# A change to a kernel

A Trainium2 kernel in raw Bass. Each change is traced through the code before it is run; then its result is given, and at the end why.

## The inputs

From the reference program:

~~~python
D_MODEL = 1024
BATCH = 1
SEQ = 1024
DEPTH = 2
DEC_BATCH = 8
DEC_SEQ = 4
PAST_LEN = 8192
PAGE_SIZE = 128
N_EVEN = (DEPTH + 1) // 2
N_ODD = DEPTH // 2
GLA_HEADS = 4
GLA_V_WIDTH = D_MODEL // 2
GLA_DV = GLA_V_WIDTH // GLA_HEADS
GLA_DK = GLA_DV // 2
GLA_K_WIDTH = GLA_HEADS * GLA_DK
GLA_RANK = 16
GLA_TAU = 16.0
GLA_CHUNK = 16
S5_WIDTH = D_MODEL - GLA_V_WIDTH
S5_GROUP = 16
S5_GROUPS = S5_WIDTH // S5_GROUP
S5_STATE = 64
LRU_WIDTH = D_MODEL
LRU_BLOCKS = 8
LRU_BLOCK = LRU_WIDTH // LRU_BLOCKS
LRU_C = 8.0
CONV_WIDTH = 4
D_FF = 4 * D_MODEL
NORM_EPS = 1e-6
EVEN_IN_WIDTH = 2 * GLA_K_WIDTH + 2 * GLA_V_WIDTH + GLA_RANK + S5_WIDTH
kernel_name = 'hybrid_gla_s5_rglru_step'
~~~

The reference program's inputs, by name, type and shape:

~~~text
x_prompt: float32 [1, 1024, 1024]
x_sample: float32 [8, 4, 1024]
state_gla: float32 [1, 8, 4, 64, 128]
state_s5_re: float32 [1, 8, 32, 64]
state_s5_im: float32 [1, 8, 32, 64]
state_lru: float32 [1, 8, 1024]
state_conv: float32 [1, 8, 3, 1024]
norm_mix_even: float32 [1, 1024]
w_in_even: float32 [1, 1024, 2064]
gla_w_a2: float32 [1, 16, 256]
gla_b_a2: float32 [1, 256]
gla_norm: float32 [1, 512]
s5_a_re: float32 [1, 32, 64]
s5_a_im: float32 [1, 32, 64]
s5_log_dt: float32 [1, 32]
s5_b_re: float32 [1, 32, 64, 16]
s5_b_im: float32 [1, 32, 64, 16]
s5_c_re: float32 [1, 32, 16, 64]
s5_c_im: float32 [1, 32, 16, 64]
s5_d: float32 [1, 32, 16]
s5_w_glu: float32 [1, 512, 512]
s5_b_glu: float32 [1, 512]
w_out_even: float32 [1, 1024, 1024]
norm_mix_odd: float32 [1, 1024]
w_in_odd: float32 [1, 1024, 2048]
conv_w: float32 [1, 4, 1024]
conv_b: float32 [1, 1024]
lru_w_r: float32 [1, 8, 128, 128]
lru_b_r: float32 [1, 1024]
lru_w_i: float32 [1, 8, 128, 128]
lru_b_i: float32 [1, 1024]
lru_lam: float32 [1, 1024]
w_out_odd: float32 [1, 1024, 1024]
norm_mlp: float32 [2, 1024]
w_up: float32 [2, 1024, 4096]
w_down: float32 [2, 4096, 1024]
norm_final: float32 [1024]
~~~

## The kernel

This version passes the check below. Parts that the changes do not touch are left out, as marked.

~~~python
from contextlib import ExitStack
import concourse.bass as bass
from concourse import mybir
F32 = mybir.dt.float32
F32R = mybir.dt.float32r
ALU = mybir.AluOpType
ACT = mybir.ActivationFunctionType
P = 128
D = 1024
KT = D // P
SEQ = 1024
NB, NS = 8, 4
T = SEQ + NB * NS
CH = 352
NCH = T // CH
FT = 4 * D // P
# ... lines 17 to 37 left out
        self.eng, self.sem, self.n, self.var, self.per = eng, sem, 0, None, 0
# ... lines 39 to 45 left out
    def link(self, ins):
        self.run(ins)
        self.wait()
    def loop(self, var, per):
        self.var, self.per, self.first = var, per, self.n
# ... lines 51 to 53 left out
def index(names):
    return {name: n for n, name in enumerate(names)}
HG = FT // 2
# ... lines 57 to 68 left out
ORDER = (6, 7, 4, 5, 2, 3, 0, 1)
# ... lines 70 to 81 left out
XW = CH
UNIT = 512
RING, SPARE, NRING = (3, 0, 1), 2, 6
F0, F1 = 1, 0
UP_MARKS, DOWN_MARKS = 11, KT
X_PARTS = 36
STEP_MARKS, STEP_EVS, STEP_UNITS = UP_MARKS + DOWN_MARKS, 6 + KT, 12
AFTER = {"u0": 2, "u1": 3, "u2": 5, "u3": 6, "u4": 7, "u5": 8, "u6": 9, "u7": 11,
         "d0": 13, "d1": 15, "d2": 17, "d3": 19}
LAST_MARK = UP_MARKS + STEP_MARKS * (HG - 1)
LAST_EV = 6 + STEP_EVS * (HG - 1)
LAST_UNIT = 8 + STEP_UNITS * (HG - 1)
X_ORDER = (ORDER, tuple(range(KT)))
X_ROWS = ((4, 5, 6, 7, 2, 3, 0, 1), tuple(range(KT)))
# ... lines 96 to 117 left out
GC = 128
NGC = SEQ // GC
BL = 16
NBL = GC // BL
# ... lines 122 to 125 left out
def trunk_kernel(nc, x_t, w_stream, w_mlp, par_d, par5_d, cst_d, w_a2, w_ri, st_gla, odd_lru, odd_conv,
# ... lines 127 to 133 left out
    with ExitStack() as ctx:
        def sem(name):
            return ctx.enter_context(nc.semaphore(name))
        def sb(stack, name, shape, dt=F32):
            return stack.enter_context(nc.sbuf_tensor(name, shape, dt))
# ... lines 139 to 151 left out
        WR = sb(ctx, "WR", [P, RAW, 1024])
        WH = sb(ctx, "WH", [P, SLOTS, 1024], F32R)
# ... lines 154 to 157 left out
        TT = sb(ctx, "TT", [P, 4, T])
# ... lines 159 to 205 left out
                S = sb(gla, "S", [P, 2, P])
# ... lines 207 to 209 left out
        X = sb(ctx, "X", [P, KT, T])
        RS = sb(ctx, "RS", [P, T])
        with ExitStack() as area:
            HH = sb(area, "HH", [P, 4, T], F32R)
            HL = sb(area, "HL", [P, 4, T], F32R)
# ... lines 215 to 223 left out
        acc = ctx.enter_context(nc.psum_tensor("acc", [P, 2, NCH, 512], F32))
# ... lines 225 to 230 left out
        XS = LA[:, 0, :]
# ... lines 232 to 256 left out
        w_hi, w_ready, v_free = sem("w_hi"), sem("w_ready"), sem("v_free")
# ... lines 258 to 268 left out
        y_ready = sem("y_ready")
        xh_done, xl_done = sem("xh_done"), sem("xl_done")
        mark = [sem("mark0"), sem("mark1")]
        evict = [sem("evict0"), sem("evict1")]
# ... lines 273 to 279 stand in the diff
        ur_done, xa_ready, wo_ready = sem("ur_done"), sem("xa_ready"), sem("wo_ready")
        st_ready, z_done = sem("st_ready"), sem("z_done")
        s5_done, s5_read = sem("s5_done"), sem("s5_read")
        g_silu = sem("g_silu")
# ... lines 284 to 291 left out
        sm_done, smc_ready, smk_ready = sem("sm_done"), sem("smc_ready"), sem("smk_ready")
# ... lines 293 to 299 left out
        def p_col(name, n):
            return par[:, PAR[name][0] + n:PAR[name][0] + n + 1]
# ... lines 302 to 309 left out
        def cols_of(c):
            return slice(c * CH, (c + 1) * CH)
# ... lines 312 to 314 left out
        def read_wait(eng, name):
            t = ACC[name]
            eng.wait_ge(acc_read[t % 2], t // 2 + 1)
# ... lines 318 to 331 left out
        def xs(layer, name, i, part):
# ... lines 333 to 339 left out
            row = X_ROWS[layer][n // 3]
            return (XH, XL)[part][:, row, n % 3 * XW:(n % 3 + 1) * XW]
        def x_temp(name, i):
            n = 3 * i + ("c3", "c2", "c4").index(name)
            return HB[:, 4 * (n // 6):4 * (n // 6) + 2, :].rearrange("p a b -> p (a b)")[:, n % 6 * XW:(n % 6 + 1) * XW]
        def ring(w, u):
            at = u % NRING % 2 * UNIT
            return w[:, RING[u % NRING // 2], at:at + UNIT]
        W_A11, W_A12 = WR[:, F0, 0:UNIT], WR[:, F0, UNIT:2 * UNIT]
        W_A21, W_A22 = WR[:, F1, 0:UNIT], WR[:, F1, UNIT:2 * UNIT]
        W_SUM = cst[:, :]
# ... lines 351 to 353 left out
        SN = [TT[:, 2, n * XW:(n + 1) * XW] for n in range(3)]
        def down_bank(m):
            return acc[:, (m + 1) % 2, :, 0:CH]
# ... lines 357 to 376 left out
        def _(sp):
# ... lines 378 to 454 left out
            for u in range(UNITS):
# ... lines 456 to 462 left out
                sp.dma_start(xz_scr[ORDER[u // 3]][:, cols_of(u % 3)], XS[:, cols_of(u % 3)]).then_inc(xz_out[u % 2], 16)
# ... lines 464 to 475 left out
            for i, k in enumerate(ORDER):
# ... lines 477 to 481 left out
                sp.dma_start(X[:, k, :], xz_scr[k]).then_inc(x_in[k], 16)
# ... lines 483 to 485 left out
            def load_mlp(layer):
                def load(slot, n, units):
                    sp.wait_ge(u_ready[layer], units)
                    sp.dma_start(WR[:, slot, :], w_mlp[layer, n]).then_inc(raw_in[layer][slot], 16)
                last = STREAM["eo3"] if layer == 0 else STREAM[f"outo{KT - 1}"]
                for slot, tile in ((F0, last - 1), (F1, last)):
                    split_wait(sp, tile)
                    sp.dma_start(WR[:, slot, :], w_mlp[layer, 1 - slot]).then_inc(raw_in[layer][slot], 16)
# ... lines 494 to 506 left out
            sp.wait_ge(u_ready[0], LAST_UNIT + 4)
# ... lines 508 to 512 left out
            for c in range(NCH):
                for k in range(0, KT, 2):
                    sp.wait_ge(y_ready, c * KT + k + 2)
                    sp.dma_start(y_t.rearrange("k p t -> p k t")[:, k:k + 2, cols_of(c)], X[:, k:k + 2, cols_of(c)])\
# ... lines 517 to 520 left out
        def _(pool):
            for n in range(POOL_LOADS):
                if n == STREAM["eo1"]:
                    done_wait(pool, "glu3")
                    pool.memset(QM[1][:, :], 0.0).then_inc(qm_zero, 1)
# ... lines 526 to 576 stand in the diff
                    pool.wait_ge(fin_add, m - 1)
                total = TT[:, 3, cols_of(0)]
                pool.tensor_tensor(total, total, TT[:, (m - 1) % 3, cols_of(0)], ALU.add).then_inc(fin_add, 1)
        @block.tensor
        def _(pe):
            def mm(out, lhs, rhs, start, stop):
                return pe.matmul(out, lhs, rhs, start=start, stop=stop)
# ... lines 584 to 587 left out
            def product(t, slots, cols, ops, nk=KT, xn=None, ks=None, free=False, beside=None, passes=PASSES):
                ks = ks or range(nk)
                for at, k in enumerate(ks):
                    if xn is not None:
                        pe.wait_ge(xl_done, xn + at + 1)
# ... lines 593 to 721 left out
            def values(tiles, beside=None):
                n = STREAM["v0"]
                for j in tiles:
# ... lines 725 to 727 left out
                    for b in range(3):
# ... lines 729 to 733 left out
                        at = (3 * j + b) * GC
# ... lines 735 to 783 left out
            def gla_front(it):
# ... lines 785 to 794 left out
                for i in range(NBL):
                    at, keys = (c * NBL + i) * 2 * BL, (i + 1) * BL
# ... lines 797 to 844 left out
            def sample_outputs(p):
# ... lines 846 to 849 left out
                for e in range(2):
                    h, at = 2 * p + e, p * 64 + e * 32
# ... lines 852 to 921 left out
            for j in range(2, KT):
# ... lines 923 to 925 left out
                product(t, lambda k: n % SLOTS, lambda k: (j % 2) * 512 + k * P, XOPS, ks=(2, 3, 0, 1) if last else range(4),
                        free=last)
# ... lines 928 to 931 left out
            def mlp(layer, r):
                def segment(out, unit, name, start, stop, chain=False, wait=False):
                    for i in range(4):
                        if wait:
                            pe.wait_ge(xs_ready, X_PARTS * layer + X_COUNT[layer][name, i])
# ... lines 937 to 940 left out
                    last.then_inc(mark[layer], 1)
                def up(u0, units, evs, snaps, first=False):
                    def ready(j):
                        pe.wait_ge(u_ready[layer], units + (j + 1))
                    ready(0)
                    if not first:
                        pe.wait_ge(evict[layer], evs - 1)
                    segment(B_CHAIN, u0, "b11", True, False, True, wait=first)
                    if first:
                        read_wait(pe, "oute6" if layer == 0 else "outo6")
                        read_wait(pe, "oute7" if layer == 0 else "outo7")
                    segment(B_F0, u0, "p1", True, False, wait=first)
                    ready(1)
                    pe.wait_ge(snap, 3 * HG * layer + snaps + 1)
                    segment(B_CHAIN, u0 + 1, "t1", False, False, True, wait=first)
# ... lines 956 to 958 left out
                    segment(B_P24, u0 + 2, "b21", True, True, wait=first)
                    segment(B_F0, u0 + 2, "p2", False, True, wait=first)
                    ready(3)
                    pe.wait_ge(snap, 3 * HG * layer + snaps + 2)
                    segment(B_CHAIN, u0 + 3, "t2", False, False, True, wait=first)
                    ready(4)
                    segment(B_P3, u0 + 4, "b22", True, True, wait=first)
                    ready(5)
                    pe.wait_ge(snap, 3 * HG * layer + snaps + 3)
                    segment(B_CHAIN, u0 + 5, "t3", False, True, True, wait=first)
                    ready(6)
                    if not first:
                        pe.wait_ge(evict[layer], evs)
                    segment(B_F1, u0 + 6, "p1", True, False)
                    ready(7)
                    pe.wait_ge(evict[layer], evs + 1)
                    segment(B_P24, u0 + 7, "n4", True, True, wait=first)
                    segment(B_F1, u0 + 7, "p2", False, True)
# ... lines 977 to 983 stand in the diff
                            pe.wait_ge(u_ready[layer], units + (m // 2 + 1))
                        pe.wait_ge(evict[layer], evs(m))
# ... lines 986 to 992 stand in the diff
                    pe.wait_ge(fin_add, SSQ_N)
                    mm(ms[:, 0, 0:CH], ones[:, :], TT[:, 3, cols_of(0)], True, True).then_inc(sum_done, 1)
                def add_square(q):
                    c, m = q // KT, q % KT
# ... lines 997 to 999 left out
                    mm(ms[:, c % 2, 0:CH], ones[:, :], TT[:, m % 4, cols_of(c)], m == 0, m == KT - 1)\
                        .then_inc(sum_done if m == KT - 1 else fin_used, 1)
                def last_down(u0):
                    pe.wait_ge(u_ready[layer], LAST_UNIT + 4)
                    pe.wait_ge(h_ready, FT * layer + FT)
                    for c in range(NCH):
                        for m in range(KT):
                            q = c * KT + m
                            b = q % 6
                            if q in (0, 3):
                                pe.wait_ge(evict[layer], LAST_EV - (q == 0))
                            if q >= 6:
# ... lines 1012 to 1018 stand in the diff
                                first_sum()
                            if q >= KT + 4:
                                add_square(q - 4)
                    for q in range(NCH * KT - 4, NCH * KT):
# ... lines 1023 to 1025 left out
                else:
                    pe.wait_ge(sum_read, 6)
                up(0, 0, 0, 0, True)
                with pe.Fori(0, HG - 1) as i:
                    units, evs = i * STEP_UNITS + 8, i * STEP_EVS + 6
# ... lines 1031 to 1037 stand in the diff
            def gate_of(n, r):
                name = "ri"[r]
                t = ACC[f"{name}{n}"]
                if r == 0:
                    pe.wait_ge(conv_done, n + 1)
                    pe.wait_ge(wri_in[n % 2], 16 * (n // 2 + 1))
                claim(t)
                for c in range(NCH):
                    last = mm(acc[:, t % 2, c, 0:CH], WRI[:, n % 2, r, :], HB[:, n, c * CH:(c + 1) * CH], True, True)
                last.then_inc(acc_done[t % 2], 1)
            pe.wait_ge(evict[0], LAST_EV + KT - 1)
            project("xb0", "xb0", xn=SPLIT["norm2"])
            pe.wait_ge(evict[0], LAST_EV + KT)
# ... lines 1051 to 1069 left out
        G_NORM = ["g_mix_even", "g_mlp0", "g_mix_odd", "g_mlp1", "g_final"]
        @block.scalar
        def _(act):
            def first_hi(k):
                act.wait_ge(x_in[k], 16)
                act.activation(XH[:, k, :], X0[:, k, :], ACT.Identity, scale=p_col(G_NORM[0], k)).then_inc(xh_done, 1)
# ... lines 1076 to 1078 left out
            def first_root():
# ... lines 1080 to 1085 left out
                act.activation(cut(RS0), bank(t), ACT.Ln, bias=few[:, 0:1], scale=1.0 / D).then_inc(acc_read[t % 2], 1)
                read_wait(act, "norm0")
                act.activation(RS0, RS0, ACT.Exp, scale=-0.5).then_inc(rs_done, 1)
                act.wait_ge(col_read, 1)
                act.activation(rs_col[:, 0:NGC], rs_col[:, 0:NGC], ACT.Exp, scale=-0.5)
                act.activation(rs_col[0:32, NGC:NGC + 1], rs_col[0:32, NGC:NGC + 1], ACT.Exp, scale=-0.5).then_inc(col_read, 1)
            def hi(n, loads=0):
# ... lines 1093 to 1096 left out
                act.activation(WH[:, n % SLOTS, :], WR[:, n % RAW, :], ACT.Copy).then_inc(w_hi, 1)
# ... lines 1098 to 1104 left out
            def square(r, i, k):
                if i >= 4:
                    act.wait_ge(ssq_add, SSQ_N * (r - 1) + i - 3)
                act.activation(TT[:, (i - 1) % 3 if i else 3, :], X[:, k, :], ACT.Square).then_inc(sq_done, 1)
            def unit_hi(layer, u, source):
# ... lines 1110 to 1112 left out
                act.activation(out, source, ACT.Copy).then_inc(u_hi[layer], 1)
            def up_hi(layer, j, u, free, raws, sums):
                if free is not None:
                    act.wait_ge(mark[layer], free)
                if j in (0, 2):
                    act.wait_ge(raw_in[layer][F0], raws)
                elif j in (6, 7):
                    act.wait_ge(raw_in[layer][F1], raws)
                else:
                    act.wait_ge(u_sum, 4 * HG * layer + sums + {1: 1, 3: 2, 4: 3, 5: 4}[j])
                unit_hi(layer, u, up_source(j))
            def down_hi(layer, j, u, free, raws):
                act.wait_ge(mark[layer], free)
                for f in (F0, F1):
                    act.wait_ge(raw_in[layer][f], raws)
                unit_hi(layer, u, down_source(j))
            def x_split(r):
                layer = r // 2
                order = X_ORDER[layer]
                def free_row(n):
                    q = n // 3
                    if layer == 0 and q < 4:
                        return
                    if q == KT - 1:
                        done_wait(act, "oute7" if layer == 0 else "outo7")
                    else:
                        act.wait_ge(x_free, q - 3 if layer == 0 else 3 + KT - 1 + q + 1)
                def plain(name, i, k, c):
                    if name != "b11":
                        free_row(X_SLOT[name, i])
                    act.activation(xs(layer, name, i, 0), X[:, k, c * XW:(c + 1) * XW], ACT.Identity, scale=p_col(G_NORM[r], k))\
                       .then_inc(xs_hi, 1)
                def b11(i):
                    plain("b11", i, order[i], 0)
                def t1(i):
                    act.wait_ge(xs_temp, KT * layer + i + 1)
                    act.activation(xs(layer, "t1", i, 0), x_temp("c3", i), ACT.Identity, scale=p_col(G_NORM[r], order[i]))\
# ... lines 1150 to 1155 stand in the diff
                def sum_of(name, i):
                    act.wait_ge(xs_temp, KT * layer + 4 + i + 1)
                    free_row(X_SLOT[name, i])
                    temp = x_temp({"t2": "c2", "t3": "c3"}[name], i)
# ... lines 1160 to 1166 stand in the diff
                act.wait_ge(mark[layer], after)
                act.activation(SN[n], B_CHAIN, ACT.Copy).then_inc(snap, 1)
# ... lines 1169 to 1175 stand in the diff
                else:
                    act.wait_ge(xl_done, SPLIT["mix"] + KT)
                for j in range(KT):
                    read_wait(act, f"oute{j}" if layer == 0 else f"outo{j}")
                    if j < 4:
                        b11(j)
                        if layer == 0:
# ... lines 1183 to 1188 stand in the diff
                        at = 2 * (1, 3, 5).index(j) if layer == 0 else 2 * (j - 4)
                        up_hi(layer, at, at, None, 16, 0)
                        up_hi(layer, at + 1, at + 1, None, 16, 0)
                    if layer == 1 and j == KT - 2:
                        for i in range(4):
                            p1(i)
                        for i in range(3):
                            outer(i)
                        sum_of("t2", 0)
                        sum_of("t2", 1)
                    if layer == 0 and j >= 4:
                        for i in {4: (0,), 5: (1,), 6: (2,), 7: ()}[j]:
                            outer(i)
                        if j == KT - 2:
                            sum_of("t2", 0)
                            sum_of("t2", 1)
                act.wait_ge(ssq_add, SSQ_N * (r - 1) + 6)
                snapshot(layer, 0, 1)
                outer(3)
                sum_of("t2", 2)
                sum_of("t2", 3)
                for i in range(4):
                    b22(i)
                snapshot(layer, 1, 3)
                for i in range(4):
                    sum_of("t3", i)
                up_hi(layer, 6, 6, 2, 16, 0)
                up_hi(layer, 7, 7, 3, 16, 0)
# ... lines 1217 to 1222 stand in the diff
                    act.activation(xs(layer, "n4", i, 0), x_temp("c4", i), ACT.Copy).then_inc(xs_hi, 1)
            def residual(r):
                def x_hi(i, k):
                    act.activation(XH[:, k, :], X[:, k, :], ACT.Identity, scale=p_col(G_NORM[r], k)).then_inc(xh_done, 1)
                for m in range(KT):
                    act.wait_ge(evict[0], LAST_EV + m + 1)
                    if m == 0:
                        act.wait_ge(h_ready, FT)
                    x_hi(m, m)
                    square(r, m, m)
                    if m == 4:
                        act.wait_ge(mark[0], LAST_MARK + 4)
                        hi(POOL_LOADS + 1)
                act.wait_ge(mark[0], LAST_MARK + KT)
# ... lines 1237 to 1243 left out
                act.activation(RS[:, :], RS[:, :], ACT.Exp, scale=-0.5).then_inc(rs_ready, 1)
            def last_norm():
                def root(c):
                    act.wait_ge(sum_done, 9 + c + 1)
                    row = RS[:, cols_of(c)]
                    act.activation(row, ms[:, c % 2, 0:CH], ACT.Ln, bias=few[:, 0:1], scale=1.0 / D).then_inc(sum_read, 1)
                    act.wait_ge(sum_read, 9 + c + 1)
                    act.activation(row, row, ACT.Exp, scale=-0.5).then_inc(rs_ready, 1)
                act.wait_ge(h_ready, FT + FT)
                for c in range(NCH):
                    for m in range(KT):
# ... lines 1255 to 1260 left out
                        row = m % 4 if c else (m - 1) % 3 if m else 3
                        act.activation(TT[:, row, cols_of(c)], X[:, m, cols_of(c)], ACT.Square).then_inc(fin_sq, 1)
# ... lines 1263 to 1265 left out
            def read_ab(q):
                s5_done_wait(act, f"ab{q}t")
                act.activation(WIN[:, :, :, :].rearrange("p r g n -> p r (g n)"), ms[:, :, :], ACT.Copy).then_inc(s5_read, 1)
# ... lines 1269 to 1271 left out
                act.activation(T7[:, :].rearrange("p (c g) -> p g c", g=GQ), ms[:, 0, 0:P].rearrange("p (g c) -> p g c", g=GQ), ACT.Copy).then_inc(s5_read, 1)
# ... lines 1273 to 1279 left out
            def read_cd_back(q):
                flat = VV(q).rearrange("p r q n -> p (r q n)")
                s5_done_wait(act, f"cd{q}b")
                act.activation(flat[:, 6 * YW:8 * YW], ms[:, 0, 0:2 * YW], ACT.Copy).then_inc(s5_read, 1)
# ... lines 1284 to 1286 left out
            def read_ef(q, halves=(0, 1)):
                for half in halves:
# ... lines 1289 to 1291 left out
                    act.activation(G[:, 4 * half * YW:4 * (half + 1) * YW].rearrange("p (j e n) -> p e j n", e=2, n=YW),
                                   ms[:, :, 0:2 * YW].rearrange("p e (j n) -> p e j n", n=YW), ACT.Copy).then_inc(s5_read, 1)
# ... lines 1294 to 1454 left out
            def read_kt(it):
# ... lines 1456 to 1458 left out
                act.activation(KTR[:, it % 2, :], ms[:, 0, 0:P], ACT.Copy).then_inc(kt_ready, 1)
            for m in range(4):
                t = ACC[f"glu{m}"]
                done_wait(act, f"glu{m}")
                act.activation(bank(t), bank(t), ACT.Sigmoid, bias=p_col("b_glu", m)).then_inc(glu_sig, 1)
                if m == 3:
                    read_kt(0)
                read_wait(act, f"glu{m}")
                act.activation(XH[:, 4 + m, :], ZS[m], ACT.Copy).then_inc(xh_done, 1)
# ... lines 1468 to 1473 left out
            for it in range(2 * NGC):
# ... lines 1475 to 1479 left out
                act.activation(K[:, p, c * GC:(c + 1) * GC], glb[:, GLB[2 + b], GC:2 * GC], ACT.Copy).then_inc(o_read, 1)
# ... lines 1481 to 1492 left out
            act.activation(K[:, :, SEQ:T], four[:, :, 1, :], ACT.Copy).then_inc(so_read, 1)
# ... lines 1494 to 1498 left out
            def head_hi(h):
                act.wait_ge(gg_done, h + 1)
                act.activation(XH[:, h, :], (Q, K)[h % 2][:, h // 2, :], ACT.Copy).then_inc(xh_done, 1)
            for first in (0, 2):
                for h in (first, first + 1):
                    t = ACC[f"head{h}"]
                    done_wait(act, f"head{h}")
                    act.activation(cut(TT[:, h % 2, :]), bank(t), ACT.Ln, bias=few[:, 0:1], scale=1.0 / P)\
                       .then_inc(acc_read[t % 2], 1)
                for h in (first, first + 1):
                    read_wait(act, f"head{h}")
                    act.activation(TT[:, h % 2, :], TT[:, h % 2, :], ACT.Exp, scale=-0.5).then_inc(head_rs, 1)
                if first == 0:
# ... lines 1512 to 1515 left out
            head_hi(3)
            act.wait_ge(ez_done, UNITS)
            hi(STREAM["eo3"])
            def mlp(layer):
# ... lines 1520 to 1529 stand in the diff
                        rounded(u, i * 2 + (u + 1), m)
                    snapshot(layer, 0, m + 1, e)
                    up_hi(layer, 5, 13, m, None, i * 4 + 4)
                    up_hi(layer, 6, 14, m + AFTER["u0"], i * 32 + 32, None)
                    snapshot(layer, 1, m + 3)
                    up_hi(layer, 7, 15, m + AFTER["u1"], i * 32 + 32, None)
                    snapshot(layer, 2, m + 6)
# ... lines 1537 to 1539 left out
                    squared(0, i * 2 + 3)
# ... lines 1541 to 1543 left out
                            up_hi(layer, j, 20 + j, m + AFTER[after], i * 32 + 64, i * 4 + 8)
                        elif j < 4:
                            down_hi(layer, j, 20 + j, m + AFTER[after], i * 32 + 64)
                    following(0, "u6")
                    squared(1, i * 2 + 4)
# ... lines 1549 to 1569 stand in the diff
                act.activation(spt[:, :], spt[:, :], ACT.Exp).then_inc(act_step, 1)
                act.wait_ge(act_step, 3)
                act.activation(spt[:, :], spt[:, :], ACT.Ln, bias=1.0).then_inc(lam_act, 1)
            def load_ri(n):
                act.dma_start(WRI[:, n % 2, :, :], w_ri[n]).then_inc(wri_in[n % 2], 16)
# ... lines 1575 to 1582 left out
            def decays_of(n):
# ... lines 1584 to 1588 left out
                read_wait(act, f"r{n}")
                if n:
                    act.wait_ge(states_done, n)
                act.activation(TT[:, 3, :], TT[:, 0, :], ACT.Tanh, scale=sp4[:, n:n + 1]).then_inc(gates_done, 1)
                act.activation(TT[:, 2, :], TT[:, 0, :], ACT.Exp, scale=sp8[:, n:n + 1]).then_inc(gates_done, 1)
                act.wait_ge(gates_done, 3 * n + 1)
                act.activation(TT[:, 3, :], TT[:, 3, :], ACT.Sqrt).then_inc(gates_done, 1)
            def inputs_of(n):
                t = ACC[f"i{n}"]
                done_wait(act, f"i{n}")
                act.activation(cut(TT[:, 1, :]), bank(t), ACT.Sigmoid, bias=p_col("b_i", n)).then_inc(acc_read[t % 2], 1)
            def gelu_gate(m):
                read_wait(act, f"gate{m}")
                act.activation(TT[:, 0, :], TT[:, 0, :], ACT.Gelu_apprx_tanh).then_inc(gelu_done, 1)
            def mix_hi(k):
                act.wait_ge(hb_ready, k + 1)
                act.activation(XH[:, k, :], HB[:, k, :], ACT.Copy).then_inc(xh_done, 1)
            for n in range(2):
                read_wait(act, f"xb{n}")
                hi(STREAM[f"xb{n}"] + SLOTS)
            act.wait_ge(lam_dve, 2)
            for n in range(KT - 1):
# ... lines 1611 to 1617 left out
                if n < KT - 2:
                    read_wait(act, f"xb{n + 2}")
# ... lines 1620 to 1630 left out
            read_wait(act, f"r{n}")
            act.activation(TT[:, 3, :], XP[:, 0:T], ACT.Tanh, scale=sp4[:, n:n + 1]).then_inc(gates_done, 1)
            free_hi(0)
            act.activation(TT[:, 2, :], XP[:, 0:T], ACT.Exp, scale=sp8[:, n:n + 1]).then_inc(gates_done, 1)
# ... lines 1635 to 1650 left out
        def _(dve):
            step = Chain(dve, dve_step)
            link = step.link
            def tt(out, a, b, op):
                return dve.tensor_tensor(out, a, b, op)
# ... lines 1656 to 1816 left out
            def build_angles(q):
# ... lines 1818 to 1822 left out
                count = over(c_("count").unsqueeze(1), shape)
# ... lines 1824 to 2051 left out
            def z_add(u):
                bank = z_bank(u)
                row = XS[:, cols_of(u % 3)]
# ... lines 2055 to 2086 left out
            dve.wait_ge(sm_done, 1)
# ... lines 2088 to 2090 left out
            for p in range(2):
                tt(KX[0:32, p, 0:NB * P].rearrange("p (s n) -> p s n", s=NB),
                   over(ms[0:32, 0, p * P:(p + 1) * P].unsqueeze(1), [32, NB, P]),
                   over(c_("bmask")[0:32, :].unsqueeze(2), [32, NB, P]), ALU.mult).then_inc(smk_ready, 1)
# ... lines 2095 to 2107 left out
            def head_gate(h):
# ... lines 2109 to 2111 left out
                stt(o, o, p_col("g_head", h), TT[:, 2 + h % 2, :], ALU.mult, ALU.mult).then_inc(head_g, 1)
# ... lines 2113 to 2138 left out
            def add_to_residual(m, t, per5=0, before=None):
                dve.wait_ge(acc_done[t % 2], per5 + (t // 2 + 1))
                if before is not None:
                    dve.wait_ge(acc_read[t % 2], before)
                tt(cut(X[:, m, :]), cut(X[:, m, :]), bank(t), ALU.add).then_inc(acc_read[t % 2], 1)
# ... lines 2144 to 2148 left out
            def unit_lo(layer, u, count, source):
                dve.wait_ge(u_hi[layer], count)
                out, high = ring(WL, u), ring(WH, u).bitcast(F32)
                if len(source.shape) == 3:
                    out, high = (x.rearrange("p (f c) -> p f c", f=2) for x in (out, high))
# ... lines 2154 to 2159 stand in the diff
                def lo(name, i, source, gain=None):
                    dve.wait_ge(xs_hi, X_PARTS * layer + X_COUNT[layer][name, i])
                    out, high = xs(layer, name, i, 1), xs(layer, name, i, 0).bitcast(F32)
                    if gain is None:
                        ins = tt(out, source, high, ALU.subtract)
                    else:
                        ins = stt(out, source, gain, high, ALU.mult, ALU.subtract)
                    ins.then_inc(xs_ready, 1)
                def x(i, c):
                    return X[:, order[i], c * XW:(c + 1) * XW]
                def g(i):
# ... lines 2171 to 2177 stand in the diff
                def b11(i):
                    lo("b11", i, x(i, 0), g(i))
                def p1(i):
                    lo("p1", i, x(i, 2), g(i))
                def t1(i):
                    lo("t1", i, x_temp("c3", i), g(i))
                def outer(i):
                    lo("b21", i, x(i + 4, 0), g(i + 4))
                    lo("p2", i, x(i + 4, 2), g(i + 4))
                def sum_of(name, i):
                    lo(name, i, x_temp({"t2": "c2", "t3": "c3", "n4": "c4"}[name], i))
                def b22(i):
                    lo("b22", i, x(i + 4, 1), g(i + 4))
                return b11, p1, t1, temps, outer, sum_of, b22
            def residual_mlp(r):
                layer = r // 2
                order = X_ORDER[layer]
                b11, p1, t1, temps, outer, sum_of, b22 = x_rests(r)
                if layer == 0:
                    dve.wait_ge(s_out, 16)
                    dve.wait_ge(ss_out, 32)
                for j in range(KT):
                    name = f"oute{j}" if layer == 0 else f"outo{j}"
                    if layer == 0:
# ... lines 2202 to 2222 stand in the diff
                        for i in range(3):
                            outer(i)
                    if layer == 0 and 4 <= j < KT - 1:
                        outer(j - 4)
                sum_of("t2", 0)
                sum_of("t2", 1)
                outer(3)
                sum_of("t2", 2)
                sum_of("t2", 3)
                for i in range(4):
                    b22(i)
                for i in range(4):
                    sum_of("t3", i)
            def residual(r):
# ... lines 2237 to 2240 left out
                dve.wait_ge(evict[0], LAST_EV)
                for m in range(KT):
                    dve.wait_ge(mark[0], LAST_MARK + m + 1)
                    tt(cut(X[:, m, :]), cut(X[:, m, :]), down_bank(m), ALU.add).then_inc(evict[0], 1)
# ... lines 2245 to 2255 left out
            def mlp(layer):
                s0, s1, s2 = SN
                t0, t1 = TT[:, 0, :], TT[:, 1, :]
# ... lines 2259 to 2262 left out
                def c11(m, e, n):
                    dve.wait_ge(snap, 3 * HG * layer + n + 1)
                    dve.wait_ge(mark[layer], m + 4)
                    tt(t0[:, chunk[0]], s0, B_P24, ALU.add).then_inc(evict[layer], 1)
                def f0(m):
                    dve.wait_ge(mark[layer], m + 5)
                    relu(t0[:, chunk[2]], B_F0, chunk[2]).then_inc(evict[layer], 1)
                def c12(m, e, n):
                    dve.wait_ge(snap, 3 * HG * layer + n + 3)
                    dve.wait_ge(mark[layer], m + 7)
                    tt(t0[:, chunk[1]], s2, B_P3, ALU.add).then_inc(evict[layer], 1)
                    dve.wait_ge(evict[layer], e + 3)
                    relu(t0[:, 0:2 * XW], t0[:, 0:2 * XW], slice(0, 2 * XW)).then_inc(t_ready, 1)
                def p5(n):
                    dve.wait_ge(snap, 3 * HG * layer + n + 2)
                    link(tt(s1, s1, s0, ALU.subtract))
                def c22(m):
                    dve.wait_ge(mark[layer], m + 8)
                    tt(t1[:, chunk[0]], B_CHAIN, s1, ALU.subtract)
                    relu(t1[:, chunk[1]], B_CHAIN, chunk[1]).then_inc(evict[layer], 1)
                def c21(m, e):
                    dve.wait_ge(mark[layer], m + 10)
                    dve.wait_ge(evict[layer], e + 4)
                    tt(t1[:, chunk[0]], t1[:, chunk[0]], B_P24, ALU.add).then_inc(evict[layer], 1)
                def f1(m, e):
                    dve.wait_ge(mark[layer], m + 11)
# ... lines 2289 to 2297 stand in the diff
                    for x in range(2):
                        hidden_lo(x, i * 2 + (x + 1))
                    up_lo(layer, 6, 14, u + 7)
                    up_lo(layer, 7, 15, u + 8)
                    dve.wait_ge(h_ready, FT * layer + (i * 2 + 2))
# ... lines 2303 to 2306 left out
                    c12(m, e, n)
# ... lines 2308 to 2313 left out
                    def following(j):
                        if not last:
                            up_lo(layer, j, 20 + j, u + (13 + j))
                        elif j < 4:
                            unit_lo(layer, 20 + j, u + (13 + j), down_source(j))
# ... lines 2319 to 2335 stand in the diff
                up_lo(layer, 7, 7, 8)
                dve.wait_ge(ssq_add, SSQ_N * r)
                c11(0, 0, 0)
                dve.wait_ge(rs_ready, 1 + 2 * layer)
                f0(0)
# ... lines 2341 to 2362 stand in the diff
                def scale(c, k):
                    row = X[:, k, cols_of(c)]
                    stt(row, row, p_col("g_final", k), RS[:, cols_of(c)], ALU.mult, ALU.mult).then_inc(y_ready, 1)
                dve.wait_ge(evict[1], LAST_EV)
                for c in range(NCH):
                    for m in range(KT):
# ... lines 2369 to 2371 left out
                        tt(X[:, m, cols_of(c)], X[:, m, cols_of(c)], acc[:, 1 - b // 3, b % 3, 0:CH], ALU.add)\
# ... lines 2373 to 2380 left out
            def lam():
                link(dve.tensor_scalar(spt[:, :], par[:, PAR["lam"][0]:PAR["lam"][1]], 0.0, None, ALU.min))
                stt(spt[:, :], spt[:, :], 2.0, par[:, PAR["lam"][0]:PAR["lam"][1]], ALU.mult, ALU.subtract).then_inc(lam_dve, 1)
# ... lines 2384 to 2394 left out
            def take_xb(n):
# ... lines 2396 to 2404 left out
                read_wait(dve, f"xb{n}")
# ... lines 2406 to 2420 left out
            def recur(n):
                dve.wait_ge(gates_done, 3 * n + 3)
                link(stt(TT[:, 3, :], TT[:, 2, :], 1.0, TT[:, 3, :], ALU.add, ALU.mult))
                read_wait(dve, f"i{n}")
# ... lines 2425 to 2482 left out
def tiles(w, m):
    k = w.shape[0] // P
    return w.reshape(k, P, m, P).transpose(2, 1, 0, 3).reshape(m, P, k * P)
def kernel(**inputs):
# ... lines 2487 to 2500 left out
    def mlp_tiles(layer):
        up = tiles(x["w_up"][layer], FT)
        up = up.reshape(FT, P, KT, P)[:, :, list(X_ORDER[layer])].reshape(FT, P, KT * P)
        down = x["w_down"][layer].reshape(FT, P, D)
        order = [up[0:4]]
# ... lines 2506 to 2572 left out
~~~

## The check

Each version is built for the chip and then run in the instruction-level simulator with its race detector on. The run must end, and the outputs must be finite and agree with the reference within bounds. A version can fail by a data race, a semaphore race, a deadlock, NaN or inf, wrong values, a read of memory that it has not written, or a refusal by the build. The simulator fills memory that was never written with NaN and refuses most reads of bytes that still belong to an earlier tile. The race detector takes semaphore waits and drains, with what follows from them, as order. Queue order serves between TensorE's matmuls and transposes, except in the row-tile case below; on another engine it does not order a compute instruction's write after an earlier compute instruction's read, whatever the distance. It also counts as data races, when nothing orders them, two engines on one PSUM bank and 32-partition quadrant, reads included; two matmuls from different row tiles of one tiling mode into one bank and quadrant; and two Pool instructions in which different Q7 cores both read or both write the same 16 partitions, the cores being counted from each operand's start partition. A wait on an engine's compute instruction covers its earlier compute instructions. Most reads of SBUF or PSUM bytes last written under another tensor's name are refused, padding included.

## Change 1, to the kernel above

~~~diff
--- before.py
+++ after.py
@@ -273,7 +273,7 @@
         snap, u_sum = sem("snap"), sem("u_sum")
         raw_in = [[sem("raw_in00"), sem("raw_in01")], [sem("raw_in10"), sem("raw_in11")]]
         u_hi, u_ready = [sem("u_hi0"), sem("u_hi1")], [sem("u_ready0"), sem("u_ready1")]
-        xs_temp, xs_hi, xs_ready = sem("xs_temp"), sem("xs_hi"), sem("xs_ready")
+        xs_scaled, xs_temp, xs_hi, xs_ready = sem("xs_scaled"), sem("xs_temp"), sem("xs_hi"), sem("xs_ready")
         t_ready, h_sq, h_hi, h_ready = sem("t_ready"), sem("h_sq"), sem("h_hi"), sem("h_ready")
         prep_act, prep_dve, const_ready = sem("prep_act"), sem("prep_dve"), sem("const_ready")
         angle_ready, pt_ready = sem("angle_ready"), sem("pt_ready")
@@ -526,51 +526,6 @@
                 if n >= RAW:
                     split_wait(pool, n - RAW)
                 pool.dma_start(WR[:, n % RAW, :], w_stream[n]).then_inc(w_first[n % RAW], 16)
-            def weight_sums(layer):
-                def s1(raws):
-                    pool.wait_ge(raw_in[layer][F1], raws)
-                    pool.tensor_tensor(W_SUM, W_A21, W_A22, ALU.add).then_inc(u_sum, 1)
-                def s2(units):
-                    pool.wait_ge(u_ready[layer], units + 2)
-                    pool.tensor_tensor(W_SUM, W_SUM, W_A11, ALU.subtract).then_inc(u_sum, 1)
-                def s4(units):
-                    pool.wait_ge(u_ready[layer], units + 4)
-                    pool.tensor_tensor(W_SUM, W_A12, W_SUM, ALU.subtract).then_inc(u_sum, 1)
-                def s3(count):
-                    pool.wait_ge(u_sum, count)
-                    pool.tensor_tensor(W_A11, W_A11, W_A21, ALU.subtract).then_inc(u_sum, 1)
-                def sums(units, earlier, raws, count):
-                    pool.wait_ge(u_ready[layer], earlier)
-                    s1(raws)
-                    s2(units)
-                    s4(units)
-                    s3(count)
-                def first(r):
-                    at = (1, 3, 5) if layer == 0 else (4, 5, 6)
-                    for j in range(KT - 1):
-                        if j < 4:
-                            k = X_ORDER[layer][j]
-                            read_wait(pool, f"oute{j}" if layer == 0 else f"outo{j}")
-                            pool.tensor_tensor(x_temp("c3", j), X[:, k, XW:2 * XW], X[:, k, 0:XW], ALU.subtract)\
-                                .then_inc(xs_temp, 1)
-                        if j == at[0]:
-                            s1(16)
-                        if j == at[1]:
-                            s2(0)
-                        if j == at[2]:
-                            s4(0)
-                            s3(4 * HG * layer + 3)
-                if layer == 0:
-                    pool.wait_ge(smk_ready, 2)
-                    pool.wait_ge(sm_done, 1)
-                else:
-                    pool.wait_ge(u_ready[0], LAST_UNIT + 4)
-                first(2 * layer + 1)
-                sums(8, 8, 32, 4 * HG * layer + 7)
-                with pool.Fori(0, HG - 2) as i:
-                    sums(i * STEP_UNITS + 20, i * STEP_UNITS + 20, i * 32 + 64, i * 4 + (4 * HG * layer + 11))
-            weight_sums(0)
-            weight_sums(1)
             for m in range(1, KT):
                 pool.wait_ge(fin_sq, m + 1)
                 if m > 1:
@@ -977,7 +932,7 @@
                 def down_weight(w, u0, m, k):
                     at = (1 - k) * 2 * P + m % 2 * P
                     return ring(w, u0 + m // 2)[:, at:at + P]
-                def down(u0, units, evs, hiddens):
+                def down(u0, units, evs, hiddens, row=0):
                     pe.wait_ge(h_ready, FT * layer + hiddens)
                     for m in range(KT):
                         if m % 2 == 0:
@@ -986,7 +941,7 @@
                         for k in range(2):
                             for c in range(NCH):
                                 for i, (w, h) in enumerate(((WH, HH), (WH, HL), (WL, HH))):
-                                    last = mm(down_bank(m)[:, c, :], down_weight(w, u0, m, k), h[:, k, cols_of(c)],
+                                    last = mm(down_bank(m)[:, c, :], down_weight(w, u0, m, k), h[:, row + k, cols_of(c)],
                                               k == 0 and i == 0, k == 1 and i == 2)
                         last.then_inc(mark[layer], 1)
                 def first_sum():
@@ -1012,7 +967,7 @@
                                 pe.wait_ge(fin_read, q - 5)
                             for k in range(2):
                                 for i, (w, h) in enumerate(((WH, HH), (WH, HL), (WL, HH))):
-                                    last = mm(acc[:, 1 - b // 3, b % 3, 0:CH], down_weight(w, u0, m, k), h[:, k, cols_of(c)],
+                                    last = mm(acc[:, 1 - b // 3, b % 3, 0:CH], down_weight(w, u0, m, k), h[:, 2 + k, cols_of(c)],
                                               k == 0 and i == 0, k == 1 and i == 2)
                             last.then_inc(fin_done, 1)
                             if q == KT + 3:
@@ -1031,7 +986,7 @@
                     up(8, units, evs, i * 3 + 3)
                     down(16, units + 8, lambda m: evs + (3 if m == 0 else 6 if m == 1 else 5 + m), i * 2 + 2)
                 if layer == 0:
-                    down(LAST_UNIT, LAST_UNIT, lambda m: LAST_EV + (-1 if m == 0 else 0 if m == 1 else m - 1), FT)
+                    down(LAST_UNIT, LAST_UNIT, lambda m: LAST_EV + (-1 if m == 0 else 0 if m == 1 else m - 1), FT, 2)
                 else:
                     last_down(LAST_UNIT)
             mlp(0, 1)
@@ -1150,6 +1105,9 @@
                        .then_inc(xs_hi, 1)
                 def p1(i):
                     plain("p1", i, order[i], 2)
+                def scaled(i):
+                    act.activation(x_temp("c4", i), X[:, order[i], XW:2 * XW], ACT.Identity, scale=p_col(G_NORM[r], order[i]))\
+                       .then_inc(xs_scaled, 1)
                 def outer(i):
                     plain("b21", i, order[i + 4], 0)
                     plain("p2", i, order[i + 4], 2)
@@ -1160,7 +1118,7 @@
                     act.activation(xs(layer, name, i, 0), temp, ACT.Copy).then_inc(xs_hi, 1)
                 def b22(i):
                     plain("b22", i, order[i + 4], 1)
-                return b11, p1, t1, outer, sum_of, b22
+                return b11, p1, t1, scaled, outer, sum_of, b22
             def snapshot(layer, n, after, free=None):
                 if free is not None:
                     act.wait_ge(evict[layer], free)
@@ -1169,7 +1127,7 @@
             def residual_mlp(r):
                 layer = r // 2
                 order = X_ORDER[layer]
-                b11, p1, t1, outer, sum_of, b22 = x_split(r)
+                b11, p1, t1, scaled, outer, sum_of, b22 = x_split(r)
                 if layer == 0:
                     act.wait_ge(s_out, 16)
                     act.wait_ge(ss_out, 32)
@@ -1183,6 +1141,8 @@
                             p1(j)
                         t1(j)
                     square(r, j, order[j])
+                    if j < 4:
+                        scaled(j)
                     if layer == 1 and j < 4:
                         hi(STREAM[f"outo{j}"] + SLOTS)
                     if j in ((1, 3, 5) if layer == 0 else (4, 5, 6)):
@@ -1217,6 +1177,7 @@
                 for i, (b, (_, lo, up)) in enumerate(zip(B_NORM, NSUM)):
                     act.wait_ge(sum_done, 3 * (r - 1) + i + 1)
                     act.activation(RS[:, lo:up], b[:, 0:up - lo], ACT.Ln, bias=few[:, 0:1], scale=1.0 / D).then_inc(sum_read, 1)
+                snapshot(layer, 2, 6)
                 act.wait_ge(sum_read, 3 * r)
                 act.activation(RS[:, :], RS[:, :], ACT.Exp, scale=-0.5).then_inc(rs_ready, 1)
                 for i in range(4):
@@ -1520,10 +1481,10 @@
                 def squared(u, tiles):
                     act.wait_ge(t_ready, FT * layer + tiles)
                     act.activation(TT[:, u, :], TT[:, u, :], ACT.Square).then_inc(h_sq, 1)
-                def rounded(u, tiles, free):
+                def rounded(u, tiles, free, row=0):
                     act.wait_ge(mark[layer], free)
                     act.wait_ge(h_sq, FT * layer + tiles)
-                    act.activation(HH[:, u, :], TT[:, u, :], ACT.Copy).then_inc(h_hi, 1)
+                    act.activation(HH[:, row + u, :], TT[:, u, :], ACT.Copy).then_inc(h_hi, 1)
                 def step(i, last=False):
                     m, e = i * STEP_MARKS + UP_MARKS, i * STEP_EVS + 6
                     for u in range(2):
@@ -1549,21 +1510,22 @@
                     following(1, "u7")
                     following(2, "d0")
                     following(3, "d1")
+                    if last:
+                        for u in range(2):
+                            rounded(u, FT - 1 + u, m + UP_MARKS, 2)
                     following(4, "d2")
-                snapshot(layer, 2, 6)
                 up_hi(layer, 0, 8, AFTER["u2"], 32, None)
                 up_hi(layer, 1, 9, AFTER["u3"], None, 4)
                 up_hi(layer, 2, 10, AFTER["u4"], 32, None)
                 squared(0, 1)
-                squared(1, 2)
                 up_hi(layer, 3, 11, AFTER["u5"], None, 4)
                 up_hi(layer, 4, 12, AFTER["u6"], None, 4)
+                squared(1, 2)
                 with act.Fori(0, HG - 2) as i:
                     step(i)
                 step(HG - 2, True)
-                for u in range(2):
-                    rounded(u, FT - 1 + u, LAST_MARK)
                 if layer == 0:
+                    act.wait_ge(mark[0], LAST_MARK)
                     hi(POOL_LOADS)
             def lam():
                 act.wait_ge(lam_dve, 1)
@@ -2154,6 +2116,12 @@
                 tt(out, source, high, ALU.subtract).then_inc(u_ready[layer], 1)
             def up_lo(layer, j, u, units):
                 unit_lo(layer, u, units, up_source(j))
+            def up_sum(layer, j, raws=None):
+                if j == 1:
+                    dve.wait_ge(raw_in[layer][F1], raws)
+                out, a, b, op = {1: (W_SUM, W_A21, W_A22, ALU.add), 3: (W_SUM, W_SUM, W_A11, ALU.subtract),
+                                 4: (W_SUM, W_A12, W_SUM, ALU.subtract), 5: (W_A11, W_A11, W_A21, ALU.subtract)}[j]
+                tt(out, a, b, op).then_inc(u_sum, 1)
             def x_rests(r):
                 layer = r // 2
                 order = X_ORDER[layer]
@@ -2171,7 +2139,7 @@
                     return p_col(G_NORM[r], order[i])
                 def temps(i):
                     c3, c2, c4 = (x_temp(name, i) for name in ("c3", "c2", "c4"))
-                    link(dve.tensor_scalar(c4, x(i, 1), g(i), None, ALU.mult))
+                    dve.wait_ge(xs_scaled, 4 * layer + i + 1)
                     link(stt(c3, x(i + 4, 1), g(i + 4), c4, ALU.mult, ALU.subtract))
                     link(stt(c2, x(i, 0), g(i), c3, ALU.mult, ALU.add))
                     stt(c4, x(i + 4, 0), g(i + 4), c2, ALU.mult, ALU.subtract).then_inc(xs_temp, 1)
@@ -2202,21 +2170,31 @@
                         dve.wait_ge(x_in[order[j]], 32)
                     add_to_residual(order[j], ACC[name])
                     read_wait(dve, name)
+                    at = None
+                    if j in ((1, 3, 5) if layer == 0 else (4, 5, 6)):
+                        at = 2 * (1, 3, 5).index(j) if layer == 0 else 2 * (j - 4)
+                    if at in (0, 2):
+                        up_sum(layer, at + 1, 16)
+                    if at == 4:
+                        up_sum(layer, 4)
                     if j < 4:
+                        tt(x_temp("c3", j), X[:, order[j], XW:2 * XW], X[:, order[j], 0:XW], ALU.subtract).then_inc(xs_temp, 1)
                         b11(j)
                         if layer == 0:
                             p1(j)
                         t1(j)
                     else:
                         temps(j - 4)
+                    if at is not None:
+                        up_lo(layer, at, at, at + 1)
+                        if at == 4:
+                            up_sum(layer, 5)
                     if j:
                         sum_square(r, j)
+                    if at is not None:
+                        up_lo(layer, at + 1, at + 1, at + 2)
                     if layer == 1 and j < 4:
                         lo_w(STREAM[f"outo{j}"] + SLOTS)
-                    if j in ((1, 3, 5) if layer == 0 else (4, 5, 6)):
-                        at = 2 * (1, 3, 5).index(j) if layer == 0 else 2 * (j - 4)
-                        up_lo(layer, at, at, at + 1)
-                        up_lo(layer, at + 1, at + 1, at + 2)
                     if layer == 1 and j == KT - 2:
                         for i in range(4):
                             p1(i)
@@ -2289,9 +2267,9 @@
                     relu(t1[:, chunk[2]], B_F1, chunk[2]).then_inc(evict[layer], 1)
                     dve.wait_ge(evict[layer], e + 6)
                     relu(t1[:, chunk[0]], t1[:, chunk[0]], chunk[0]).then_inc(t_ready, 1)
-                def hidden_lo(u, count):
+                def hidden_lo(u, count, row=0):
                     dve.wait_ge(h_hi, FT * layer + count)
-                    tt(HL[:, u, :], TT[:, u, :], HH[:, u, :].bitcast(F32), ALU.subtract).then_inc(h_ready, 1)
+                    tt(HL[:, row + u, :], TT[:, u, :], HH[:, row + u, :].bitcast(F32), ALU.subtract).then_inc(h_ready, 1)
                 def turn(i, last=False):
                     m, e, n, u = i * STEP_MARKS + UP_MARKS, i * STEP_EVS + 6, i * 3 + 3, i * STEP_UNITS + 8
                     up_lo(layer, 5, 13, u + 6)
@@ -2319,17 +2297,28 @@
                     def add(k):
                         dve.wait_ge(mark[layer], m + (UP_MARKS + k + 1))
                         tt(cut(X[:, k, :]), cut(X[:, k, :]), down_bank(k), ALU.add).then_inc(evict[layer], 1)
+                    def sums(j, raws=None):
+                        if not last:
+                            up_sum(layer, j, raws)
                     add(0)
                     following(0)
+                    sums(1, i * 32 + 64)
                     add(1)
                     following(1)
+                    sums(3)
                     add(2)
                     following(2)
                     add(3)
                     following(3)
+                    sums(4)
                     add(4)
+                    if last:
+                        hidden_lo(0, FT - 1, 2)
                     add(5)
+                    if last:
+                        hidden_lo(1, FT, 2)
                     following(4)
+                    sums(5)
                     add(6)
                     add(7)
                 up_lo(layer, 6, 6, 7)
@@ -2341,22 +2330,24 @@
                 for i in range(4):
                     x_rests(r)[5]("n4", i)
                 up_lo(layer, 0, 8, 9)
+                up_sum(layer, 1, 32)
+                c12(0, 0, 0)
                 up_lo(layer, 1, 9, 10)
-                c12(0, 0, 0)
+                up_sum(layer, 3)
                 up_lo(layer, 2, 10, 11)
                 p5(0)
                 c22(0)
+                up_lo(layer, 3, 11, 12)
+                up_sum(layer, 4)
                 c21(0, 0)
                 f1(0, 0)
-                up_lo(layer, 3, 11, 12)
                 up_lo(layer, 4, 12, 13)
+                up_sum(layer, 5)
                 with dve.Fori(0, HG - 2) as i:
                     step.loop(i, 1)
                     turn(i)
                 step.end(HG - 2)
                 turn(HG - 2, True)
-                for x in range(2):
-                    hidden_lo(x, FT - 1 + x)
                 if layer == 0:
                     lo_w(POOL_LOADS)
             def last_norm():
~~~

### Trace

1. Hunks in the diff's order.
 - A semaphore `xs_scaled` is added.
 - Pool loses `weight_sums`: s1 to s4 on `W_SUM` and `W_A11`, the `x_temp("c3")` differences, and their waits.
 - PE `down` gains `row`. Layer 0's last `down` passes 2, and `last_down` reads `h[:, 2 + k, ...]`.
 - ACT gains `scaled(i)`, which writes c4 in `HB`. `snapshot(layer, 2, 6)` moves ahead of the `Exp` on `RS`. The last `rounded` pair moves into `step(..., True)` with row 2. `squared(1, 2)` moves later.
 - DVE gains `up_sum`, the c3 difference and a wait on `xs_scaled`. In `residual_mlp` `up_lo` is reordered. `hidden_lo` gains `row`. `turn` and the code before the loop gain sums between `up_lo` calls.

2. The waits that leave with Pool are these.
 - s1 waited on `raw_in[layer][F1]`, and `sums` on `u_ready >= earlier` before it.
 - s2 waited on `u_ready >= units + 2`, and s4 on `u_ready >= units + 4`.
 - s3 waited on `u_sum >= count`, where that count is Pool's own s4.
 - The `first` part waited on `smk_ready`, `sm_done` or `u_ready[0]`, and on `read_wait`.
 `up_sum` keeps only the `raw_in` wait, for j == 1. Every other order has to come from its neighbours.

3. Is `cst` (the bytes of `W_SUM`) free at layer 0's first `up_sum(1)`? DVE runs `dve.wait_ge(sm_done, 1)` earlier. The `bmask` read is DVE's own, and by j = 1 `read_wait(dve, name)` has waited on a later DVE add, which covers it. Closed.

4. `residual_mlp`, layer 0, steps j = 1, 3, 5.
 - j = 1: `up_sum(1)`, `up_lo(0)`, `sum_square`, `up_lo(1)`.
 - j = 2 and j = 3: each `add_to_residual` increments `acc_read`, and `read_wait(dve, name)` waits for it. That covers the `W_SUM` read by `up_lo(1)` before `up_sum(3)` rewrites `W_SUM`.
 - j = 5: the same wait covers `up_lo(3)` before `up_sum(4)`, and the `W_A11` read by `up_sum(3)` before `up_sum(5)` writes `W_A11`.
 Layer 1 has j = 4, 5, 6 with the same `read_wait` in each trip. ACT's reads are covered because `unit_lo` waits on `u_hi`. These trips are ordered.

5. Can the j loop hang? ACT's `t1(0)` needs `xs_temp >= 1`; DVE gives that increment before `b11(0)`. ACT's `up_hi(1)` needs `u_sum >= 1`, which `up_sum(1)` gives earlier in j = 1. `up_hi(5)` needs 4, and `up_sum(5)` comes before `up_lo(5)`. `temps(0)` at j = 4 needs `xs_scaled >= 1`, given by ACT at j = 0; layer 1 starts from 4. No cycle appears.

6. c3 and c4. The `lo` for t1 waits on `xs_hi`, which ACT raises after `xs_temp`, so its read follows the c3 write. `temps` reads c4 after `xs_scaled`, and `link` waits between its steps. c4 is rewritten only after two links. The earlier users of `HB` are partly in left-out lines; the printed `read_wait(act, ...)` and `xl_done` waits stand before `scaled`.

7. `snapshot(layer, 2, 6)`. Mark 6 is the sixth segment, "t2", which needs `snap` 2, already given. PE's t3 waits for snap 3. The Ln reads that precede it have given `sum_read`. `SN[2]` lies in TT row 2, and `ssq_add >= ... + 6` was waited on before snapshot 0. No fault.

8. Last hidden tile. HG = 16, so at i = 14 m = 277 and `m + UP_MARKS` = 288. Rows 2 and 3 of `HH` and `HL` lie inside `[P, 4, T]`. `rounded` raises `h_hi` to 31 and 32; `hidden_lo(0, 31, 2)` and `hidden_lo(1, 32, 2)` wait for those and bring `h_ready` to 32; PE waits for 32 and reads rows 2 and 3. While PE still reads rows 0 and 1 the new writes go elsewhere. The removed `LAST_MARK` wait is put back as `act.wait_ge(mark[0], LAST_MARK)` before `hi(POOL_LOADS)`. Closed.

9. The code before DVE's loop has no `read_wait` between sums. Its order is:
 `up_lo(layer, 0, 8, 9)`, `up_sum(layer, 1, 32)`, `c12(0, 0, 0)`, `up_lo(layer, 1, 9, 10)`, `up_sum(layer, 3)`, `up_lo(layer, 2, 10, 11)`.
 `up_source` is in left-out lines, but ACT's waits identify its source: j = 1 waits for `u_sum` + 1, the first sum, which lives in `W_SUM`. The old s2 waited for the second unit's `u_ready` before it rewrote `W_SUM`, and that agrees.

10. Does anything order the `W_SUM` read of `up_lo(1, 9)` before the `W_SUM` write of `up_sum(3)`? `unit_lo` waits on `u_hi` before its subtract, then increments `u_ready` to 10. The next DVE instruction is `tt(W_SUM, W_SUM, W_A11, ALU.subtract)`, with no wait: `if j == 1:` guards the only one. The `u_hi` wait reaches back to `up_sum(1)` and ACT's copy, so the read after write is ordered. It cannot cover the subtract that follows it. Queue order does not order a write after an earlier read on DVE under the check. The Trainium skill's VectorE page likewise says that the per-op DRAIN is a start-to-start gap and not a data-visibility fence.

11. Is such a wait really used by the surrounding code on DVE? `turn` runs `hidden_lo`, which reads TT, and then `dve.wait_ge(h_ready, FT * layer + (i * 2 + 2))` on DVE's own increments. Pool's removed s3 also waited on its own `u_sum` before writing `W_A11`. The new pair has no counterpart.

12. Remaining pairs. `up_lo(3, 11)` and then `up_sum(4)` repeat the pattern on `W_SUM`: `link` in `p5` comes before that `up_lo`, not after it. In `turn`, `following(1)` then `sums(3)`, and `following(3)` then `sums(4)`, repeat it in trips i = 0 to 13. `sums(1)` follows the previous tile's `up_lo(4)` with waits such as `t_ready`-era `evict` waits between. `up_sum(5)` is ordered: `up_lo(4)` waits for `u_hi`, which follows `u_sum` from `up_sum(4)`, and that covers `up_sum(3)`'s read of `W_A11`.

13. Weighing. The counts, rows and moved snapshot hold, and no cycle was found. The unordered `W_SUM` rewrite behind `up_lo(1, 9)` exists on every schedule and is first met in layer 0 before the loop. In practice the values would probably come out right, but the race detector should report a same-engine write after read. The forecast is a data race.

Verdict before the run: it fails with a data race (chance of passing: 7 in 100).

### Result

The version passed the check. It also gave the right result on a Trainium2 chip.

## Why change 1 passed

A near version failed with a data race:

~~~text
RaceCondition: Single-core race (core 0)
WRITE(WH) without proper synchronization with prior op READ(WH) which is PE instruction #6630, but this WRITE is only synchronized with PE instructions through #6613.
Prior Instruction I-3823 :  PE Matmult out=[dt.float32@acc_set+2560:[[3072, 128], [1, 352]]] in=[dt.float32r@HL_set+1760:[[4224, 128], [1, 352]], dt.float32r@WH_set+3072:[[4096, 128], [1, 128]]] start_tensor_calc=False stop_tensor_calc=False tile_size=(128, 128) tile_position=(0, 0) 
[cut]
~~~

From that version to this one:

~~~diff
--- before.py
+++ after.py
@@ -1526,4 +1526,5 @@
                 step(HG - 2, True)
                 if layer == 0:
+                    act.wait_ge(mark[0], LAST_MARK)
                     hi(POOL_LOADS)
             def lam():
~~~

The riskiest place is the WH slot that ACT refills after layer 0's loop. The old `rounded(u, FT - 1 + u, LAST_MARK)` came before `hi(POOL_LOADS)` and held it until mark 11 + 19·15 = 296. The change moves that pair into `step` and lowers its wait to `m + UP_MARKS` = 288. What keeps the order is `act.wait_ge(mark[0], LAST_MARK)`, the one line that the near version lacks.

The message fits exactly. `HL_set+1760` is row 1, chunk 2; `acc_set+2560` is bank group 1, chunk 2; `WH_set+3072` is slot 3, offset 0. With `RING`, that is the loop's `down`, m = 4, unit 18 of the step. Each m takes 18 matmuls and #6630 is the 17th, so m = 3 ends at #6613. ACT's strongest mark wait left is then `following(3, "d1")`, mark 277 + 15 = 292, the end of m = 3. The write is likely `hi(POOL_LOADS)`; the message cut leaves the writer out. `last_down` and layer 0's last `down` use units 188 to 191, slots 0 and 1, so mark 296 is enough for slot 3.

The `W_SUM` rewrites on DVE were not reported. Those of `up_sum` 3 and 4, which the trace calls unordered, are in place: the write's own instruction reads the same bytes. That this satisfies the detector is likely, not shown.

The trace in hindsight. The forecast of step 13, built on steps 10 and 12, was wrong. Steps 10 and 12 rightly found no wait between an `up_lo` and the `W_SUM` rewrite behind it, and step 13 made of this a race that the detector should report; the run has none. They did not notice that `up_sum` 3, 4 and 5 all read the bytes they write, while the only one that does not, `up_sum(1)`, keeps `dve.wait_ge(raw_in[layer][F1], raws)`. The stated queue-order rule alone would still suggest a report, so the in-place reading is inferred from the pass. Step 10 also leaned on the visibility warning of the Trainium skill's VectorE page, which concerns a read after a write; on the start of the next op the same page says that it waits for the pipe to empty, but also that an op that is not held starts earlier. So the page does not settle a write after a read on the chip; the chip run gave the right result.

Step 12 was right to close `sums(1)` by `evict` waits: `c12` waits for `evict` at e + 3, which DVE's own adds raise, after the previous tile's `up_lo(4)` and before `sums(1)`. The `raw_in` wait is likely a second order, since `load` first waits on `u_ready`. Step 8 found the deciding line but did not work out the slot or mark 292.

To carry over. When a change moves an instruction whose wait also protected later work on its engine, find the strongest wait left before that work and count it against the last reader of the buffer. For a same-engine rewrite, note whether it is in place before calling it a reported race.
